# A change to a kernel

A Trainium2 kernel in Tile. Each change is traced through the code before it is run; then its result is given, and at the end why.

## The inputs

From the reference program:

~~~python
D_MODEL = 1024
BATCH = 1
SEQ = 512
DEPTH = 2
MEM_LEN = 256
N_MIXERS = 2
N_RET_LAYERS = (DEPTH + 1) // 2
N_CONV_LAYERS = DEPTH // 2
MIX_WIDTH = 2 * D_MODEL
XATTN_HEADS = 4
XATTN_WIDTH = MIX_WIDTH // 4
XATTN_HEAD_DIM = XATTN_WIDTH // XATTN_HEADS
BRANCH_WIDTH = MIX_WIDTH - XATTN_WIDTH
RET_HEADS = 8
RET_QK_DIM = D_MODEL // RET_HEADS
RET_V_DIM = BRANCH_WIDTH // RET_HEADS
CHUNK = 128
CONV_WIDTH = 31
ROPE_BASE = 10000.0
EPS = 1e-6
RET_IN_WIDTH = 2 * D_MODEL + BRANCH_WIDTH + XATTN_WIDTH + MIX_WIDTH
CONV_IN_WIDTH = 2 * BRANCH_WIDTH + XATTN_WIDTH + MIX_WIDTH
kernel_name = "hybrid_retention_conformer_memxattn"
_drawn_inputs = setup_inputs
def setup_inputs(seed: int = 0) -> dict:
    key = jax.random.key(seed)
    ks = jax.random.split(key, 20)
    f32 = jnp.float32
    nrm = lambda k, shape, scale: jax.random.normal(k, shape, f32) * scale
    x = jax.random.normal(ks[0], (BATCH, SEQ, D_MODEL), f32)
    mem = jax.random.normal(ks[1], (BATCH, MEM_LEN, D_MODEL), f32)
    offset = jax.random.randint(ks[2], (BATCH, 1), 0, 1024, dtype=jnp.int32)
    positions = offset + jnp.arange(SEQ, dtype=jnp.int32)[None, :]
    return {
        "x": x,
        "mem": mem,
        "positions": positions,
        "mem_norm_g": 1.0 + nrm(ks[3], (D_MODEL,), 0.02),
        "w_mem_kv": nrm(ks[4], (D_MODEL, 2 * XATTN_WIDTH), D_MODEL ** -0.5),
        "norm_pre_g": 1.0 + nrm(ks[5], (DEPTH, D_MODEL), 0.02),
        "norm_post_g": 1.0 + nrm(ks[6], (DEPTH, D_MODEL), 0.02),
        "ret_w_in": nrm(ks[7], (N_RET_LAYERS, D_MODEL, RET_IN_WIDTH), D_MODEL ** -0.5),
        "ret_w_out": nrm(ks[8], (N_RET_LAYERS, MIX_WIDTH, D_MODEL), MIX_WIDTH ** -0.5),
        "conv_w_in": nrm(ks[9], (N_CONV_LAYERS, D_MODEL, CONV_IN_WIDTH), D_MODEL ** -0.5),
        "conv_dw_w": nrm(ks[10], (N_CONV_LAYERS, CONV_WIDTH, BRANCH_WIDTH), CONV_WIDTH ** -0.5),
        "conv_dw_b": nrm(ks[11], (N_CONV_LAYERS, BRANCH_WIDTH), 0.02),
        "conv_ln_g": 1.0 + nrm(ks[12], (N_CONV_LAYERS, BRANCH_WIDTH), 0.02),
        "conv_ln_b": nrm(ks[13], (N_CONV_LAYERS, BRANCH_WIDTH), 0.02),
        "conv_w_out": nrm(ks[14], (N_CONV_LAYERS, MIX_WIDTH, D_MODEL), MIX_WIDTH ** -0.5),
    }
def setup_inputs(seed=0):
    import zlib
    import numpy as np
    out = dict(_drawn_inputs(seed))
    spreads = {}
    factors = {'mem_norm_g': 8.0,
     'norm_post_g': 2.702,
     'conv_ln_g': 27.524,
     'conv_ln_b': 27.15,
     'conv_dw_b': 3.322}
    for name, (base, spread) in spreads.items():
        noise = np.random.default_rng([zlib.crc32(name.encode()), seed]).standard_normal(out[name].shape)
        drawn = base * np.exp(spread * noise) if base else spread * noise
        out[name] = __import__('jax').numpy.asarray(drawn.astype(out[name].dtype))
    for name, factor in factors.items():
        out[name] = (out[name] * factor).astype(out[name].dtype)
    return out
~~~

## The kernel

This version passes the check below. Parts that the changes do not touch are left out, as marked.

~~~python
import math
from contextlib import ExitStack
import numpy as np
import concourse.bass as bass
import concourse.tile as tile
from concourse import mybir
from concourse._compat import with_exitstack
F32 = mybir.dt.float32
F32R = mybir.dt.float32r
I32 = mybir.dt.int32
AF = mybir.ActivationFunctionType
ALU = mybir.AluOpType
AX = mybir.AxisListType
PSUM = bass.MemoryType.PSUM
DRAM = bass.MemoryType.DRAM
P = 128
S = 512
NT = S // P
D = 1024
KD = D // P
M = 256
NH = 8
DK = 128
DV = 192
XH = 4
BW = 1536
NB = BW // P
CW = 31
EPS = 1e-6
SCALE = 1.0 / math.sqrt(128.0)
G = 512
GAMMA_LOG = np.log1p(-np.exp2(-5.0 - np.arange(NH, dtype=np.float64)))
CHUNK_DECAY = [float(np.exp(P * g)) for g in GAMMA_LOG]
WARM = 10
DBG = 1
RATE = (2.0, 2.0, 2.0, 2.0, 2.0, 2.0, 2.2, 2.2, 2.0, 2.0)
XA = {0: (0, 7, 13), 1: (4, 11, 19), 2: (9, 17, 25), 3: (15, 23, 30)}
LN = (28, 12, 14, 0, 3)
MAGIC = 12582912.0
TWO_PI = 2.0 * math.pi
def _bits(v, step):
    return round(v / step) * step
PI1 = _bits(TWO_PI, 2.0**-12)
PI2 = _bits(TWO_PI - PI1, 2.0**-24)
PI3 = TWO_PI - PI1 - PI2
def _turns(p):
    from fractions import Fraction
    one = 1 << 260
    def atan_inv(n):
        t = one // n
        s, k, sign = t, 3, -1
        while t:
            t //= n * n
            s += sign * (t // k)
            sign, k = -sign, k + 2
        return s
    pi = 4 * (4 * atan_inv(5) - atan_inv(239))
    f = Fraction((1 << p) * one, 2 * pi)
    f -= f.__floor__()
    if f > Fraction(1, 2):
        f -= 1
    c1 = round(f * 2**12) / 2.0**12
    r = f - Fraction(c1)
    c2 = round(r * 2**24) / 2.0**24
    c3 = float(r - Fraction(c2))
    q = 2.0**-p
    return c1 * q, c2 * q, c3 * q
TA = _turns(22)
TB = _turns(12)
@with_exitstack
def trunk(ctx, tc, x, mem, pos, g_cols, w_mem, post_g, w0, w1, dw_w, dw_b,
          ln_g, ln_b, c_mask, c_xi, c_zeta, c_inv, c_eye, out):
    nc = tc.nc
    ET = mybir.EngineType
    ctx.enter_context(tc.manual_schedule(
        engines={ET.PE, ET.Activation, ET.DVE, ET.Pool, ET.SP}))
    gp = ctx.enter_context(tc.tile_pool(name="gp", bufs=1))
    ps = ctx.enter_context(tc.tile_pool(name="ps", bufs=1, space=PSUM))
    dp = ctx.enter_context(tc.tile_pool(name="dp", bufs=1, space=DRAM))
    uid = [0]
    def nm(s):
        uid[0] += 1
        return f"{s}_{uid[0]}"
    def mm_ps():
        return ps.tile([P, 512], F32, tag="mm", bufs=4, name=nm("mm"))
    def tp_ps():
        return ps.tile([P, 512], F32, tag="tp", bufs=2, name=nm("tp"))
    def acc_ps():
        return ps.tile([P, 512], F32, tag="acc", bufs=2, name=nm("acc"))
    def big(dt, shape):
        return gp.tile(shape, dt, tag="big", bufs=8, name=nm("big"))
    def w4(shape=(P, D), dt=F32):
        return gp.tile(list(shape), dt, tag="w4", bufs=4, name=nm("w4"))
    def tiny(shape):
        return gp.tile(shape, F32, tag="tiny", bufs=32, name=nm("tiny"))
    ident = gp.tile([P, P], F32, name="ident")
    ones = gp.tile([P, P], F32, name="ones")
    nhalf = gp.tile([P, 8], F32, name="nhalf")
    gcols = gp.tile([P, 3, KD], F32, name="gcols")
    mkT = gp.tile([P, XH, M], F32, name="mkT")
    mv = gp.tile([P, 2, XH * P], F32, name="mv")
    taps = gp.tile([P, NB, CW], F32, name="taps")
    cvec = gp.tile([P, 3, NB], F32, name="cvec")
    zeta = gp.tile([P, NH], F32, name="zeta")
    inv = gp.tile([P, 1], F32, name="inv")
    x1d = dp.tile([S, D], F32, name="x1d")
# ... lines 107 to 115 left out
    units += [w1[i] for i in range(w1.shape[0])]
    nu = len(units)
    raws, his, los = {}, {}, {}
    sent = {"dma": 0, "conv": 0, "use": 0, "ahead": 0}
    held = []
    def send(upto):
        for i in range(sent["dma"], min(upto, sent["conv"] + 3, nu)):
            raws[i] = gp.tile([P, 2, G], F32, tag="wraw", bufs=3, name=nm("wraw"))
            nc.sync.dma_start(out=raws[i], in_=units[i].rearrange("p (k c) -> p k c", k=2))
            sent["dma"] = i + 1
    def conv_units(upto):
        for i in range(sent["conv"], min(upto, nu)):
            send(i + 1)
            hi = gp.tile([P, 2, G], F32R, tag="whi", bufs=5, name=nm("whi"))
            lo = gp.tile([P, 2, G], F32R, tag="wlo", bufs=5, name=nm("wlo"))
            raw = raws.pop(i)
            if i == 0:
                for k in range(2):
                    nc.scalar.copy(out=hi[:, k], in_=raw[:, k])
                    nc.vector.tensor_tensor(out=lo[:, k], in0=raw[:, k], in1=hi[:, k].bitcast(F32),
                                            op=ALU.subtract)
            else:
                nc.scalar.copy(out=hi, in_=raw)
            if i == 0:
                pass
            elif i < 12 or 56 <= i < 72 or i in (73, 75, 119, 121) or i > 122:
                nc.vector.tensor_tensor(out=lo, in0=raw, in1=hi.bitcast(F32), op=ALU.subtract)
            else:
                for k in range(2):
                    nc.gpsimd.tensor_tensor(out=lo[:, k], in0=raw[:, k],
                                            in1=hi[:, k].bitcast(F32), op=ALU.subtract)
            his[i], los[i] = hi, lo
            sent["conv"] = i + 1
    def prefetch():
        n = sent["use"]
        base = min(held) if held else n - 1
        conv_units(min(n + sent["ahead"], base + 5))
        send(sent["conv"] + 3)
    def next_unit(hold=False):
        i = sent["use"]
        sent["use"] += 1
        if hold:
            held.append(i)
        conv_units(i + 1)
        prefetch()
        return his.pop(i), los.pop(i)
    def release():
        held.pop(0)
        prefetch()
    filler, gls = [], {}
    def step():
        filler.pop(0)[1]()
    def weave(chunks, sides=(), fill=0.0):
        at = {}
        for pos_, fn in sides:
            at.setdefault(pos_, []).append(fn)
        due = 0.0
        for i, c in enumerate(chunks):
            c()
            due += fill
            for fn in at.pop(i, ()):
                fn()
                due += fill
            if DBG and i == len(chunks) - 1: print("filler", len(filler), due)
            while filler and due >= filler[0][0] and (filler[0][2] is None or filler[0][2] in gls):
                due -= filler[0][0]
                step()
            due = min(due, 2.0)
        assert not at, at
    def split3(dst, lhs, rhs, start, stop):
        (lh, ll), (rh, rl) = lhs, rhs
        nc.tensor.matmul(dst, lh, rh, start=start, stop=False)
        nc.tensor.matmul(dst, lh, rl, start=False, stop=False)
        nc.tensor.matmul(dst, ll, rh, start=False, stop=stop)
    def proj(hT, tok_major, evac, n=S):
        cnt = n // P if tok_major else 4
        acc, unit = [], []
        def chunk(u, a):
            if not acc:
                acc.extend(mm_ps() for _ in range(cnt))
            if a == 0:
                unit[:] = next_unit()
            hi, lo = unit
            for k in range(2):
                kt = 2 * u + k
                hs = hT(kt)
                if tok_major:
                    lhs = tuple(t[:, a * P:(a + 1) * P] for t in hs)
                    split3(acc[a], lhs, (hi[:, k, :], lo[:, k, :]), kt == 0, kt == 7)
                else:
                    lhs = tuple(w[:, k, a * P:(a + 1) * P] for w in (hi, lo))
                    split3(acc[a][:, :n], lhs, hs, kt == 0, kt == 7)
            if u == 3:
                evac(a, acc[a])
        return [lambda u=u, a=a: chunk(u, a) for u in range(4) for a in range(cnt)]
    def proj_halves(hT, evac, tok_major=False):
        acc, us = [], []
        def chunk_tok(a, kh):
            if not acc:
                acc.extend(mm_ps() for _ in range(4))
            for u in (2 * kh, 2 * kh + 1):
                if len(us) <= u:
                    us.append(next_unit(True))
                for kt in (2 * u, 2 * u + 1):
                    split3(acc[a], tuple(t[:, a * P:(a + 1) * P] for t in hT(kt)),
                           tuple(w[:, kt % 2, :] for w in us[u]), kt == 0, kt == 7)
                if a == 3:
                    release()
            if kh:
                evac(a, acc[a])
        if tok_major:
            return [lambda a=a, kh=kh: chunk_tok(a, kh) for a0 in (0, 2) for kh in range(2)
                    for a in (a0, a0 + 1)]
        def chunk(f, u, a):
            if not acc:
                acc.extend(mm_ps() for _ in range(4))
            if len(us) <= u:
                us.append(next_unit(True))
            fs = slice(f * 256, (f + 1) * 256)
            for kt in (2 * u, 2 * u + 1):
                w = tuple(w[:, kt % 2, a * P:(a + 1) * P] for w in us[u])
                split3(acc[a][:, fs], w, tuple(t[:, fs] for t in hT(kt)), kt == 0, kt == 7)
            if f == 1 and u == 3:
                evac(a, acc[a])
            if f == 1 and a == 3:
                release()
        return [lambda f=f, u=u, a=a: chunk(f, u, a)
                for f in range(2) for u in range(4) for a in range(4)]
    def rstd_two(ss):
        v, w, r = tiny([P, 1]), tiny([P, 1]), tiny([P, 1])
        nc.gpsimd.tensor_scalar(out=v, in0=ss[:, 0:1], scalar1=1.0 / D, scalar2=EPS,
                                op0=ALU.mult, op1=ALU.add)
        nc.gpsimd.tensor_scalar(out=w, in0=ss[:, 1:2], scalar1=1.0 / D, scalar2=v,
                                op0=ALU.mult, op1=ALU.add)
        nc.gpsimd.tensor_tensor(out=r, in0=w, in1=nhalf[:, 0:1], op=ALU.pow)
        return r
    def rstd_of(ss, n, width):
        v = tiny([P, width])
        nc.gpsimd.tensor_scalar(out=v, in0=ss, scalar1=1.0 / n, scalar2=EPS,
                                op0=ALU.mult, op1=ALU.add)
        r = tiny([P, width])
        nc.gpsimd.tensor_tensor(out=r, in0=v, in1=nhalf[:, :width], op=ALU.pow)
        return r
    def spread(col, dg, sp):
        for t in range(NT):
            nc.vector.tensor_scalar(out=dg[:, t * P:(t + 1) * P], in0=ident,
                                    scalar1=col[:, t:t + 1], scalar2=None, op0=ALU.mult)
        nc.tensor.matmul(sp, ones, dg, start=True, stop=True)
        return sp
    def bcast(row, n):
        return row.rearrange("(o n) -> o n", o=1).broadcast_to([P, n])
    def sum_squares(xt, junk):
        ss = tiny([P, 1])
        nc.scalar.activation(out=junk, in_=xt, func=AF.Square, accum_out=ss)
        return ss
    def transp(pt, xs, kp, ts_=(0, 1)):
        for t in ts_:
            for k in range(2):
                kt = 2 * kp + k
                nc.tensor.transpose(pt[:, (2 * k + t) * P:(2 * k + t + 1) * P],
                                    xs[t][:, kt * P:(kt + 1) * P], ident)
    def split_T(pt, kp, gcol, dst):
        for k in range(2):
            kt = 2 * kp + k
            hi, lo = dst(kt)
            src = pt[:, k * 256:(k + 1) * 256]
            nc.scalar.activation(out=hi, in_=src, func=AF.Copy, scale=gcol[:, kt:kt + 1])
        for k in range(2):
            kt = 2 * kp + k
            hi, lo = dst(kt)
            src = pt[:, k * 256:(k + 1) * 256]
            nc.vector.scalar_tensor_tensor(out=lo, in0=src, scalar=gcol[:, kt:kt + 1],
                                           in1=hi.bitcast(F32), op0=ALU.mult, op1=ALU.subtract)
    def transpose_split(xs, kp, gcol, dst):
        pt = tp_ps()
        transp(pt, xs, kp)
        split_T(pt, kp, gcol, dst)
    def normed(xt):
        xn = w4()
        r = rstd_of(sum_squares(xt, xn), D, 1)
        nc.vector.tensor_scalar(out=xn, in0=xt, scalar1=r, scalar2=None, op0=ALU.mult)
        return xn
    def make_hT():
        h = [[big(F32R, [P, 4, S]) for _ in range(2)] for _ in range(2)]
        def dst(half):
            return lambda kt: tuple(h[kt // 4][i][:, kt % 4, half * 256:(half + 1) * 256]
                                    for i in range(2))
        def get(kt):
            return tuple(h[kt // 4][i][:, kt % 4, :] for i in range(2))
        return dst, get
# ... lines 306 to 315 left out
    def x_load(half):
        xt = big(F32, [P, 2, D])
        nc.sync.dma_start(out=xt, in_=x[half * 256:(half + 1) * 256, :]
                          .rearrange("(t p) d -> p t d", p=P))
        xp.append(xt)
    warm = mm_ps()
    for i in range(WARM):
# ... lines 323 to 327 left out
    def mem_rstd():
        for t in range(2):
            mr[t] = rstd_of(sum_squares(mts[t], w4()), D, 1)
    kks = {}
    def evac_k(a, acc):
        kks[a] = w4([P, G])
        nc.scalar.activation(out=kks[a], in_=acc, func=AF.Copy, scale=mr[a])
    def mk_T(a):
        pt = tp_ps()
        for h in range(XH):
            nc.tensor.transpose(pt[:, h * P:(h + 1) * P], kks[a][:, h * P:(h + 1) * P], ident)
        nc.vector.tensor_copy(out=mkT[:, :, a * P:(a + 1) * P],
                              in_=pt.rearrange("p (h n) -> p h n", h=XH))
    def evac_v(a, acc):
        nc.scalar.activation(out=mv[:, a, :], in_=acc, func=AF.Copy, scale=mr[a])
# ... lines 343 to 351 left out
    def x_norm(half):
        xs[half] = [normed(xp[half][:, t, :]) for t in range(2)]
# ... lines 354 to 358 left out
    def xattn(xq, gx, yx):
        pes, pTs = {}, {}
        def scores(t):
            mx, nb = tiny([P, XH]), tiny([P, XH])
            scs = []
            for hp in range(2):
                sc = tp_ps()
                scs.append(sc)
                for j in range(2):
                    h = 2 * hp + j
# ... lines 369 to 371 left out
                nc.vector.reduce_max(out=mx[:, hs], in_=sc.rearrange("p (a b) -> p a b", a=2),
                                     axis=AX.X)
                nc.vector.tensor_scalar(out=nb[:, hs], in0=mx[:, hs], scalar1=-SCALE, scalar2=None,
                                        op0=ALU.mult)
            pes[t] = scs, nb
        def exps(t):
            scs, nb = pes[t]
            pe, sm = w4([P, XH, M]), tiny([P, XH])
            for h in range(XH):
                nc.scalar.activation(out=pe[:, h, :],
                                     in_=scs[h // 2][:, (h % 2) * M:(h % 2 + 1) * M],
                                     func=AF.Exp, bias=nb[:, h:h + 1], scale=SCALE,
                                     accum_out=sm[:, h:h + 1])
            pes[t] = pe, sm
        def probs(t):
            pe, sm = pes[t]
            ri = tiny([P, XH])
            nc.vector.reciprocal(out=ri, in_=sm)
            for h in range(XH):
                nc.scalar.activation(out=pe[:, h, :], in_=pe[:, h, :], func=AF.Copy,
                                     scale=ri[:, h:h + 1])
            pes[t] = pe
        def p_T(t):
            pe, pT = pes.pop(t), w4([P, 2, XH, P])
            pTs[t] = pT
            for m in range(2):
                pt = tp_ps()
                for h in range(XH):
                    nc.tensor.transpose(pt[:, h * P:(h + 1) * P], pe[:, h, m * P:(m + 1) * P], ident)
                nc.scalar.copy(out=pT[:, m], in_=pt.rearrange("p (h n) -> p h n", h=XH))
        def av(t):
            pT, po = pTs.pop(t), tp_ps()
            for h in range(XH):
                for m in range(2):
                    nc.tensor.matmul(po[:, h * P:(h + 1) * P], mv[:, m, h * P:(h + 1) * P],
                                     pT[:, m, h, :], start=m == 0, stop=m == 1)
            tok = slice(t * P, (t + 1) * P)
            g = gx[:, :, tok]
            nc.vector.tensor_tensor(out=g, in0=po.rearrange("p (h n) -> p h n", h=XH), in1=g,
                                    op=ALU.mult)
            nc.scalar.copy(out=yx[0][:, :, tok], in_=g)
        def yx_lo(t):
            tok = slice(t * P, (t + 1) * P)
            nc.vector.tensor_tensor(out=yx[1][:, :, tok], in0=gx[:, :, tok],
                                    in1=yx[0][:, :, tok].bitcast(F32), op=ALU.subtract)
        def sides(at):
            out = []
            for t, (s, p, a) in at.items():
                out += [(s, scores, t), (s + 1, exps, t), (s + 3, probs, t), (p, p_T, t),
                        (a, av, t), (a + 2, yx_lo, t)]
            return [(pos_, lambda fn=fn, t=t: fn(t)) for pos_, fn, t in out]
        return sides
    def part_of(sides, n):
        return [(pos_ - 16 * n, fn) for pos_, fn in sides if pos_ // 16 == n]
    def evac_copy(dst):
        return lambda a, acc: nc.scalar.copy(out=dst[:, a, :], in_=acc)
    def evac_silu(dst):
        return lambda a, acc: nc.scalar.activation(out=dst[:, a, :], in_=acc, func=AF.Silu)
    def out_proj(yT, layer, res, finish, junk, sides, mids=()):
        gpo = gp.tile([P, D], F32, tag="gb", bufs=1, name=nm("gpo"))
        nc.sync.dma_start(out=gpo, in_=bcast(post_g[layer], D))
        ss = [tiny([P, 2]) for _ in range(NT)]
        hold, acc, w = {}, [], []
        def mms(t, j, w):
            k = j % 2
            split3(acc[t], tuple(y[:, t * P:(t + 1) * P] for y in yT(j)),
                   (w[0][:, k, :], w[1][:, k, :]), j == 0, j == 15)
        def sumsq(t, half):
            nc.scalar.activation(out=junk(), in_=acc[t], func=AF.Square,
                                 accum_out=ss[t][:, half:half + 1])
        def lead(half, u, t):
            if u == 0 and t == 0:
                acc[:] = [mm_ps() for _ in range(NT)]
            if t == 0:
                w[:] = next_unit()
            for j in (2 * u, 2 * u + 1):
                mms(t, j, w)
            if u == 7:
                if "o0" not in hold:
                    wide = gp.tile([P, 3, NT, G], F32, tag="wide", bufs=1, name=nm("o0"))
                    hold["o0"] = wide[:, 0]
                    hold["xr"] = wide[:, 1:].rearrange("p a t c -> p (a t c)") \
                                            .rearrange("p (t d) -> p t d", t=NT)
                    nc.sync.dma_start(out=hold["xr"], in_=res.rearrange("(t p) d -> p t d", p=P))
                sumsq(t, 0)
                nc.vector.tensor_tensor(out=hold["o0"][:, t, :], in0=acc[t], in1=gpo[:, :G],
                                        op=ALU.mult)
        def last(t, part):
            if t == 0:
                hold[part] = next_unit(True)
            for j in range(8 + 2 * part, 10 + 2 * part):
                mms(t, j, hold[part])
            if t == NT - 1:
                held.pop(0)
            if part < 3:
                return
# ... lines 468 to 471 left out
        def post(t):
            y, r = hold["xr"][:, t, :], hold["r", t]
            for src, cs in ((hold["o0"][:, t, :], slice(0, G)), (hold["og", t], slice(G, D))):
                nc.vector.scalar_tensor_tensor(out=y[:, cs], in0=src, scalar=r,
                                               in1=y[:, cs], op0=ALU.mult, op1=ALU.add)
            finish(t, y)
        weave([lambda u=u, t=t: lead(0, u, t) for u in range(8) for t in range(NT)], sides)
        weave([lambda u=u, t=t: lead(1, u, t) for u in range(4) for t in range(NT)])
        weave([lambda t=t, p_=p_: last(t, p_) for t in range(NT) for p_ in range(4)],
              [(4 * t + 4, lambda t=t: post(t)) for t in range(NT - 1)] + list(mids))
        return lambda: post(NT - 1)
    def split_y(dst, j, src, lo_engine):
        yh, yl = dst[0][j], dst[1][j]
        nc.scalar.copy(out=yh, in_=src)
        lo_engine.tensor_tensor(out=yl, in0=src, in1=yh.bitcast(F32), op=ALU.subtract)
    def y_pair():
        return [[t[:, j, :] for j in range(4)] for t in (big(F32R, [P, 4, S]), big(F32R, [P, 4, S]))]
    with tc.tile_pool(name="l0", bufs=1) as lp:
        def w2(tag, bufs, shape=(P, S)):
            return lp.tile(list(shape), F32, tag=tag, bufs=bufs, name=nm(tag))
        cosT = lp.tile([P, S], F32, name="cosT")
        sinT = lp.tile([P, S], F32, name="sinT")
# ... lines 494 to 497 left out
        def rope_tables():
            pool = [w4([P, 4, 256]) for _ in range(2)]
            ang, tot, a, w, sn, cs, n = (pool[i // 4][:, i % 4, :] for i in range(7))
            def ts(o, i, a, b, op0, op1):
                nc.vector.tensor_scalar(out=o, in0=i, scalar1=a, scalar2=b, op0=op0, op1=op1)
            def stt(o, i, a, j, op1=ALU.add):
                nc.vector.scalar_tensor_tensor(out=o, in0=i, scalar=a, in1=j, op0=ALU.mult, op1=op1)
            def rnd(o, i, scale):
                ts(o, i, scale, MAGIC, ALU.mult, ALU.add)
                ts(o, o, MAGIC, 1.0, ALU.subtract, ALU.mult)
            nc.vector.tensor_copy(out=ang, in_=posi)
            nc.vector.tensor_scalar(out=ang, in0=ang, scalar1=inv, scalar2=None, op0=ALU.mult)
            for i, (pw, cs_) in enumerate(((22, TA), (12, TB))):
                rnd(a, ang, 2.0**-pw)
# ... lines 512 to 516 left out
                if i == 0:
                    stt(tot, a, cs_[2], w)
                else:
                    stt(w, a, cs_[2], w)
                    nc.vector.tensor_tensor(out=tot, in0=tot, in1=w, op=ALU.add)
# ... lines 522 to 530 left out
            pi = float(np.nextafter(np.float32(math.pi), np.float32(0)))
            ts(ang, ang, pi, -pi, ALU.min, ALU.max)
            nc.scalar.activation(out=sn, in_=ang, func=AF.Sin)
            nc.scalar.activation(out=cs, in_=ang, func=AF.Sin, scale=0.5)
            nc.vector.tensor_tensor(out=cs, in0=cs, in1=cs, op=ALU.mult)
            ts(cs, cs, -2.0, 1.0, ALU.mult, ALU.add)
            for hf in range(2):
# ... lines 538 to 542 left out
                ts(sinT[64:128, tok], sn[src], -1.0, 1.0, ALU.mult, ALU.mult)
        xq, gx = big(F32, [P, XH, S]), None
        yx = None
        vb = gp.tile([P, NT, BW], F32, tag="wide", bufs=1, name="vb")
        def evac_vb(c):
            return lambda t, acc: nc.scalar.copy(out=vb[:, t, c * G:(c + 1) * G], in_=acc)
# ... lines 549 to 555 left out
        yx = [big(F32R, [P, XH, S]) for _ in range(2)]
        xa = xattn(xq, gx, yx)({0: (1, 7, 11), 1: (9, 15, 19), 2: (17, 23, 27), 3: (25, 31, 34)})
        weave(proj(hT, True, evac_vb(1)), part_of(xa, 0))
        weave(proj(hT, True, evac_vb(2)), part_of(xa, 1))
        def rope(src, tag):
            a = w2("ra", 2)
            b = w2("rb", 2)
            nc.vector.tensor_tensor(out=a, in0=src, in1=cosT, op=ALU.mult)
            nc.vector.tensor_tensor(out=b[0:64], in0=src[64:128], in1=sinT[64:128], op=ALU.mult)
            nc.vector.tensor_tensor(out=b[64:128], in0=src[0:64], in1=sinT[0:64], op=ALU.mult)
            o = w2(tag, 2)
            nc.gpsimd.tensor_tensor(out=o, in0=a, in1=b, op=ALU.add)
            return o
        qk, mxs = {}, {}
        def evac_qk(g):
            def evac(a, acc):
                qk[2 * g + a // 2, a % 2] = rope(acc, "qk"[a % 2])
            return evac
        def load_mx(g):
            mx = mxs[g] = w2("mx", 2, [P, 2, 2, P])
            for i, c in enumerate((c_mask, c_xi)):
                nc.sync.dma_start(out=mx[:, i], in_=c[:, 2 * g * P:(2 * g + 2) * P]
                                  .rearrange("p (h n) -> p h n", h=2))
        def head(h, at):
# ... lines 580 to 595 left out
            def keys():
                k = qk[h, 1]
                kp = tp_ps()
                for c in range(NT - 1):
                    cc = slice(c * P, (c + 1) * P)
                    nc.tensor.transpose(kp[:, cc], k[:, cc], ident)
                kz = hold["kz"] = w2("kz", 1, [P, 3 * P])
                nc.scalar.activation(out=kz, in_=kp[:, :3 * P], func=AF.Copy,
                                     scale=zeta[:, h:h + 1])
            def state(cs):
                st = hold.setdefault("st", [])
                up = tp_ps()
                for c in cs:
# ... lines 609 to 611 left out
                for c in cs:
                    ud = up[:, (c % 2) * 256:(c % 2) * 256 + DV]
                    s_ = lp.tile([P, DV], F32, tag="st", bufs=4, name=nm("st"))
                    if c == 0:
                        nc.vector.tensor_copy(out=s_, in_=ud)
                    else:
                        nc.vector.scalar_tensor_tensor(out=s_, in0=st[-1], scalar=CHUNK_DECAY[h],
                                                       in1=ud, op0=ALU.mult, op1=ALU.add)
                    st.append(s_)
            def outs(cs):
                if cs[0] == 0:
# ... lines 623 to 625 left out
                for c in cs:
                    od = op[:, (c % 2) * 256:(c % 2) * 256 + DV]
                    nc.tensor.matmul(od, hold["sT"][:, c, :], vb[:, c, vs], start=True, stop=c == 0)
                    if c:
                        nc.tensor.matmul(od, hold["qx"][:, c - 1, :], hold["st"][c - 1],
                                         start=False, stop=True)
                    ops.append(od)
                for c in cs:
                    bs = tiny([P, 6])
# ... lines 635 to 643 left out
            def norm():
                mvs, ops, r = hold["mvs"], hold["ops"], hold["r"]
                for c in range(NT):
                    nc.vector.tensor_scalar(out=vb[:, c, vs], in0=ops[c], scalar1=mvs[:, c, 0:1],
                                            scalar2=r[:, c:c + 1], op0=ALU.subtract, op1=ALU.mult)
            parts = ((0, score), (1, keys), (3, lambda: state((0, 1))), (4, lambda: state((2,))),
                     (5, lambda: outs((0, 1))), (6, lambda: outs((2, 3))), (7, norm))
            return [(at + pos_, fn) for pos_, fn in parts]
        def head_sides(g):
            nxt_ = [(4, lambda: load_mx(g + 1))] if g < 3 else []
            return nxt_ + head(2 * g, 1) + head(2 * g + 1, 8)
        weave(proj(hT, False, evac_qk(0)), part_of(xa, 2) + [(8, lambda: load_mx(0))])
        for g in range(1, 4):
            weave(proj(hT, False, evac_qk(g)), head_sides(g - 1))
        def evac_gate(c):
            def evac(t, acc):
                sg = w2("ra", 2)
                nc.scalar.activation(out=sg, in_=acc, func=AF.Silu)
                vv = vb[:, t, c * G:(c + 1) * G]
                nc.vector.tensor_tensor(out=vv, in0=vv, in1=sg, op=ALU.mult)
            return evac
        ym = {}
        def y_T(ct):
            def go():
                c, j = ct // 4, ct % 4
                if j == 0:
                    ym[c] = y_pair()
                pt = tp_ps()
                for t in range(NT):
                    nc.tensor.transpose(pt[:, t * P:(t + 1) * P], vb[:, t, ct * P:(ct + 1) * P],
                                        ident)
                split_y(ym[c], j, pt, nc.vector)
            return go
# ... lines 677 to 679 left out
        def yT0(j):
            if j >= 4:
                return tuple(s[j % 4] for s in ym[j // 4 - 1])
            return tuple(s[:, j, :] for s in yx)
        nxt = {}
        def fin0(t, y):
            if t == 0:
                nxt["dst"], nxt["get"] = make_hT()
            nc.sync.dma_start(out=x1d[t * P:(t + 1) * P, :], in_=y)
            nxt["y", t] = y
        def sq(t):
            y = nxt["y", t]
            nxt[t] = w4()
            ss = tiny([P, 2])
            for i in range(2):
                cs = slice(i * G, (i + 1) * G)
                nc.scalar.activation(out=nxt[t][:, cs], in_=y[:, cs], func=AF.Square,
                                     accum_out=ss[:, i:i + 1])
            nxt["r", t] = rstd_two(ss)
        def scale(t):
            nc.vector.tensor_scalar(out=nxt[t], in0=nxt["y", t], scalar1=nxt["r", t],
                                    scalar2=None, op0=ALU.mult)
        def x1_T(kp):
            transpose_split([nxt[0], nxt[1]], kp, gcols[:, 2], nxt["dst"](0))
        post3 = out_proj(yT0, 0, x, fin0, lambda: w2("ra", 2),
                         [(2 * i, y_T(4 + i)) for i in range(8)],
                         [(13 + kp, lambda kp=kp: x1_T(kp)) for kp in range(3)]
                         + [(4 * t + i, lambda t=t, f=f: f(t))
                            for t in range(3) for i, f in ((5, sq), (6, scale))])
        hT = nxt["get"]
    with tc.tile_pool(name="l1", bufs=1) as lp:
        def w2(tag, bufs, shape=(P, S)):
            return lp.tile(list(shape), F32, tag=tag, bufs=bufs, name=nm(tag))
        PR = 5
        PAD = CW - 1
        NOFFS = [[0, 0], [5, 5], [6, 6], [7, 7], [9, 9], [10, 10]]
        cy = gp.tile([P, NB, S], F32, tag="wide", bufs=1, name="cy")
        def evac_ug(g):
            keep = {}
            def evac(a, acc):
                if a % 2 == 0:
                    keep["u"] = acc
                    return
                gl = lp.tile([P, PAD + S], F32, tag="gl", bufs=8, name=nm("gl"))
                nc.gpsimd.memset(gl[:, :PAD], 0.0)
                nc.scalar.activation(out=gl[:, PAD:], in_=acc, func=AF.Sigmoid)
                nc.vector.tensor_tensor(out=gl[:, PAD:], in0=keep["u"], in1=gl[:, PAD:],
                                        op=ALU.mult)
                gls[2 * g + a // 2] = gl
            return evac
        parts, accs = {}, {}
        def product(ct, k):
            gl, tap = gls[ct], taps[:, ct, k:k + 1]
            if k == 0:
                parts[ct] = w2("part", 2)
                nc.scalar.activation(out=parts[ct], in_=gl[:, k:k + S], func=AF.Identity,
                                     scale=tap, bias=cvec[:, 0, ct:ct + 1])
                return
            pr = w2("pr", PR)
            nc.scalar.activation(out=pr, in_=gl[:, k:k + S], func=AF.Copy, scale=tap)
            nc.gpsimd.tensor_tensor(out=parts[ct], in0=parts[ct], in1=pr, op=ALU.add)
        def tap_sum(ct, k, noff):
            if k == noff:
                accs[ct] = acc_ps()
            gl, ac, tap = gls[ct], accs[ct], taps[:, ct, k:k + 1]
            o = cy[:, ct, :] if k == CW - 1 else ac
            if k == 0:
                nc.vector.tensor_scalar(out=o, in0=gl[:, k:k + S], scalar1=tap,
                                        scalar2=cvec[:, 0, ct:ct + 1], op0=ALU.mult, op1=ALU.add)
                return
            nc.vector.scalar_tensor_tensor(
                out=o, in0=gl[:, k:k + S], scalar=tap,
                in1=parts[ct] if k == noff else ac, op0=ALU.mult, op1=ALU.add)
        def products(g):
            return [(0, lambda ct=2 * g + j, k=k: product(ct, k), 2 * g + j)
                    for k in range(max(NOFFS[g])) for j in range(2) if k < NOFFS[g][j]]
        def tap_sums(g):
            return [(1, lambda ct=2 * g + j, k=k: tap_sum(ct, k, NOFFS[g][j]), 2 * g + j)
                    for k in range(CW) for j in range(2) if k >= NOFFS[g][j]]
        def merge(a, b, stop=0.9):
            out, m = [], 0
            for i, f in enumerate(a):
                out.append(f)
                while m < len(b) and (i + 1) / len(a) >= stop * (m + 1) / len(b):
                    out.append(b[m])
                    m += 1
            return out + b[m:]
        late = {}
        def x1_T2():
            late["pt"] = [tp_ps(), tp_ps(), acc_ps(), acc_ps()]
            for kp in range(4):
                transp(late["pt"][kp], [nxt[2], None], kp, (0,))
        def x1_T3():
            for kp in range(4):
                transp(late["pt"][kp], [None, nxt[3]], kp, (1,))
                split_T(late["pt"][kp], kp, gcols[:, 2], nxt["dst"](1))
        NM = NB - 4
        ln = {}
        def gather(key, tile_):
            if key not in ln:
                ln[key] = tile_
                return
            if key + "s" not in ln:
                ln[key + "s"] = w2("sum", 1)
                nc.gpsimd.tensor_tensor(out=ln[key + "s"], in0=ln[key], in1=tile_, op=ALU.add)
                return
            nc.gpsimd.tensor_tensor(out=ln[key + "s"], in0=ln[key + "s"], in1=tile_, op=ALU.add)
        summed = []
        def done(g):
            summed.append(g)
            if g < 4:
                for ct in (2 * g, 2 * g + 1):
                    gather("ysum", cy[:, ct, :])
        def shift(ct):
            z = cy[:, ct, :]
            nc.vector.tensor_tensor(out=z, in0=z, in1=ln["m0s"], op=ALU.subtract)
        def square(ct):
            sq = w2("pr", PR)
            nc.scalar.activation(out=sq, in_=cy[:, ct, :], func=AF.Square)
            return sq
        def m0_mean():
            if DBG: print("m0", len(filler), len(summed))
            while len(summed) < NM // 2:
                step()
            m0 = tp_ps()
            nc.tensor.matmul(m0, ones, ln["ysums"], start=True, stop=True)
            ln["m0s"] = w2("m0", 1)
            nc.scalar.mul(out=ln["m0s"], in_=m0, mul=1.0 / (NM * P))
            ln["sq"] = []
            at = filler.index(mark) if mark in filler else 0
            rest, tail = filler[:at], [f for f in filler[at:] if f is not mark]
            more = [f for ct in range(NM) for f in moments(ct)]
            late = moments(NM) + moments(NM + 1) + [(0, late_mean, None)]
            n = len(more) * len(rest) // (len(rest) + len(tail))
            filler[:] = merge(rest, more[:n]) + merge(tail, more[n:] + late)
        mark = (0, lambda: None, None)
        def moments(ct):
            return [(1, lambda: shift(ct), None), (0, lambda: gather("dsum", square(ct)), None)]
        def late_mean():
            ln["d2"] = w2("part", 2)
            nc.gpsimd.tensor_tensor(out=ln["d2"], in0=cy[:, NM, :], in1=cy[:, NM + 1, :],
                                    op=ALU.add)
        def proj_conv(g):
            return proj(hT, False, evac_ug(g))
        R = RATE
        sent["ahead"] = 1
        weave(proj_halves(hT, evac_ug(0)),
              [(0, lambda: x1_T(3)), (2, post3), (4, x1_T2), (5, lambda: sq(3)), (7, lambda: scale(3)), (9, x1_T3)])
        sent["ahead"] = 3
        filler.extend(tap_sums(0)[:30])
        weave(proj_conv(1), fill=R[0])
        while filler:
            step()
        filler.extend(merge(tap_sums(0)[30:], products(1)))
        filler.append((0, lambda: done(0), None))
        weave(proj_conv(2), fill=R[1])
        for g in range(1, 3):
            filler.extend(merge(tap_sums(g), products(g + 1)))
            filler.append((0, lambda g=g: done(g), None))
        xq = big(F32, [P, XH, S])
        weave(proj(hT, False, evac_copy(xq)), fill=R[2])
        weave(proj_conv(3), fill=R[3])
        weave(proj_conv(4), fill=R[4])
        for g in range(3, 4):
            filler.extend(merge(tap_sums(g), products(g + 1)))
            filler.append((0, lambda g=g: done(g), None))
        gx = big(F32, [P, XH, S])
        weave(proj(hT, False, evac_silu(gx)), fill=R[5])
        yx = [big(F32R, [P, XH, S]) for _ in range(2)]
        xa = xattn(xq, gx, yx)(XA)
        weave(proj_conv(5), part_of(xa, 0), R[6])
        filler.extend(merge(tap_sums(4), products(5)))
        filler.append(mark)
        filler.extend(tap_sums(5))
        gates = [None] * 3
        def gate(c, sides, fill):
            if c < 2:
                g = big(F32, [P, 4, S])
                gates[c] = [g[:, j, :] for j in range(4)]
            else:
                gates[c] = [lp.tile([P, PAD + S], F32, tag="gl", bufs=8, name=nm("g2"))[:, :S]
                            for _ in range(4)]
            weave(proj(hT, False, lambda a, acc: nc.scalar.activation(
                out=gates[c][a], in_=acc, func=AF.Silu)), sides, fill)
        def ln_ready():
            if DBG: print("ready", len(filler))
            while filler:
                step()
            for ct in (NB - 2, NB - 1):
                shift(ct)
                ln["sq"].append(square(ct))
            nc.vector.tensor_tensor(out=ln["d2"], in0=cy[:, NB - 2, :], in1=ln["d2"], op=ALU.add)
            nc.vector.tensor_tensor(out=ln["d2"], in0=cy[:, NB - 1, :], in1=ln["d2"], op=ALU.add)
        def ln_sums():
            el, vr = tp_ps(), tp_ps()
            for i, sq in enumerate([ln["dsums"]] + ln["sq"]):
                nc.tensor.matmul(vr[0:1, :], ones[:, 0:1], sq, start=i == 0, stop=i == 2)
            nc.tensor.matmul(el, ones, ln["d2"], start=True, stop=True)
            es = ln["es"] = w2("m0", 1)
            nc.scalar.mul(out=es, in_=el, mul=1.0 / BW)
            e2 = w2("pr", PR)
            nc.vector.scalar_tensor_tensor(out=e2[0:1, :], in0=es[0:1, :], scalar=-float(BW),
                                           in1=es[0:1, :], op0=ALU.mult, op1=ALU.mult)
            vrow = ln["vrow"] = w2("pr", PR)
            nc.vector.tensor_tensor(out=vrow[0:1, :], in0=vr[0:1, :], in1=e2[0:1, :], op=ALU.add)
            for ct in range(3):
                centre(ct)
        def centre(ct):
            z = cy[:, ct, :]
            nc.vector.tensor_tensor(out=z, in0=z, in1=ln["es"], op=ALU.subtract)
        def ln_cols():
            vcol = tp_ps()
            for t in range(NT):
                nc.tensor.matmul(vcol[:, t:t + 1], ln["vrow"][0:1, t * P:(t + 1) * P],
                                 ones[0:1, 0:1], start=True, stop=True)
            vs_ = tiny([P, NT])
            nc.vector.tensor_copy(out=vs_, in_=vcol[:, :NT])
            ln["r"] = rstd_of(vs_, BW, NT)
        def ln_spread():
            ln["rb"] = spread(ln["r"], w2("pr", PR), acc_ps())
        ym = {}
        def z_norm(ct):
            z = cy[:, ct, :]
            if ct > 2:
                centre(ct)
            nc.vector.tensor_tensor(out=z, in0=z, in1=ln["rb"], op=ALU.mult)
            nc.scalar.activation(out=z, in_=z, func=AF.Silu, scale=cvec[:, 1, ct:ct + 1],
                                 bias=cvec[:, 2, ct:ct + 1])
        def z_gate(ct):
            c, j = ct // 4, ct % 4
            z = cy[:, ct, :]
            nc.vector.tensor_tensor(out=z, in0=z, in1=gates[c][j], op=ALU.mult)
            if ct in (0, 4):
                ym[c] = y_pair()
            if ct == 8:
                lo = big(F32R, [P, 4, S])
                ym[c] = [[], [lo[:, i, :] for i in range(4)]]
            if ct >= 8:
                ym[c][0].append(lp.tile([P, PAD + S], F32R, tag="gl", bufs=8,
                                        name=nm("yh"))[:, :S])
            split_y(ym[c], j, z, nc.gpsimd)
        def z_step(ct):
            if ct < NB:
                z_norm(ct)
            if ct:
                z_gate(ct - 1)
        mean_at = [[(LN[0] - 16 * c, m0_mean)] if LN[0] // 16 == c else [] for c in range(2)]
        gate(0, part_of(xa, 1) + mean_at[0], R[7])
        gate(1, part_of(xa, 2) + mean_at[1], R[8])
        gate(2, [(LN[1], ln_ready), (LN[2], ln_sums)], R[9])
        def fin1(t, y):
            nc.sync.dma_start(out=out[t * P:(t + 1) * P, :], in_=y)
        def yT1(j):
            if j >= 4:
                return tuple(s[j % 4] for s in ym[j // 4 - 1])
            return tuple(s[:, j, :] for s in yx)
        out_proj(yT1, 1, x1d, fin1, lambda: w2("pr", PR),
                 [(LN[3], ln_cols), (LN[4], ln_spread)]
                 + [(LN[4] + (i + 1) // 2, lambda i=i: z_step(i)) for i in range(NB + 1)])()
def _units(w, cols):
    k = w.shape[0]
    g = np.ascontiguousarray(w[:, cols]) if cols is not None else w
    n = g.shape[1] // G
    return g.reshape(k // 256, 2, P, n, G).transpose(3, 0, 2, 1, 4).reshape(n * (k // 256), P, 2 * G)
def _pairs(a, b, n):
    return [c for i in range(2 * n) for base in (a, b) for c in range(base + P * i, base + P * i + P)]
def kernel(**inputs):
    import concourse.bacc as bacc
    from concourse.bass_utils import run_bass_kernel_spmd
    a = {k: np.asarray(v) for k, v in inputs.items()}
    r_ = lambda s, e: list(range(s, e))
    cols0 = (r_(2048, 2560) + r_(3584, 4096) + r_(5632, 6144) + r_(2560, 3584) + _pairs(0, 1024, 4)
             + r_(4096, 5632))
    ug = _pairs(0, 1536, 6)
    cols1 = ug[:1536] + r_(3072, 3584) + ug[1536:2560] + r_(5120, 5632) + ug[2560:] + r_(3584, 5120)
    rows = r_(1536, 2048) + r_(0, 1536)
    w0 = np.concatenate([_units(a["ret_w_in"][0], cols0), _units(a["ret_w_out"][0][rows], None)])
    w1 = np.concatenate([_units(a["conv_w_in"][0], cols1), _units(a["conv_w_out"][0][rows], None)])
    idx = np.arange(P, dtype=np.float64)
    rel = idx[None, :] - idx[:, None]
    mask = np.where(rel[:, None, :] >= 0,
                    SCALE * np.exp(np.maximum(rel, 0)[:, None, :] * GAMMA_LOG[None, :, None]), 0.0)
    xi = np.broadcast_to(np.exp((idx[None, None, :] + 1) * GAMMA_LOG[None, :, None]), (P, NH, P))
    zeta = SCALE * np.exp((P - 1 - idx[:, None]) * GAMMA_LOG[None, :])
    inv = (10000.0 ** (-np.arange(64, dtype=np.float64) / 64)).astype(np.float32)
    chan = lambda v: np.ascontiguousarray(v.reshape(NB, P).T)
    host = {
# ... lines 967 to 969 left out
        "g_cols": np.concatenate([v.reshape(KD, P).T for v in (a["mem_norm_g"], *a["norm_pre_g"])], 1),
        "w_mem": _units(a["w_mem_kv"], None),
        "post_g": a["norm_post_g"],
        "w0": w0,
# ... lines 974 to 980 left out
        "c_zeta": zeta.astype(np.float32),
        "c_inv": np.concatenate([inv, inv])[:, None],
        "c_eye": np.eye(P, dtype=np.float32),
    }
    host = {k: np.ascontiguousarray(v) for k, v in host.items()}
    nc = bacc.Bacc("TRN2", target_bir_lowering=False, num_devices=1)
    aps = [nc.dram_tensor(f"in_{k}", v.shape, mybir.dt.from_np(v.dtype), kind="ExternalInput").ap()
           for k, v in host.items()]
    o = nc.dram_tensor("out_0", (S, D), F32, kind="ExternalOutput").ap()
# ... lines 990 to 994 left out
~~~

## The check

Each version is built for the chip and then run in the instruction-level simulator with its race detector on. The run must end, and the outputs must be finite and agree with the reference within bounds. A version can fail by a data race, a semaphore race, a deadlock, NaN or inf, wrong values, a read of memory that it has not written, or a refusal by the build. The simulator fills memory that was never written with NaN and refuses most reads of bytes that still belong to an earlier tile. Tile gives a tile its slot at its first write; tiles of one tag take their slots in the order in which the code first writes them, while other ready work may be reordered; a deadlock over slots is found when the kernel is built. The race detector takes semaphore waits and drains, with what follows from them, as order. Queue order serves between TensorE's matmuls and transposes, except in the row-tile case below; on another engine it does not order a compute instruction's write after an earlier compute instruction's read, whatever the distance. It also counts as data races, when nothing orders them, two engines on one PSUM bank and 32-partition quadrant, reads included; two matmuls from different row tiles of one tiling mode into one bank and quadrant; and two Pool instructions in which different Q7 cores both read or both write the same 16 partitions, the cores being counted from each operand's start partition. A wait on an engine's compute instruction covers its earlier compute instructions. Most reads of SBUF or PSUM bytes last written under another tensor's name are refused, padding included.

## Change 1, to the kernel above

~~~diff
--- before.py
+++ after.py
@@ -35,7 +35,8 @@
 DBG = 1
 RATE = (2.0, 2.0, 2.0, 2.0, 2.0, 2.0, 2.2, 2.2, 2.0, 2.0)
 XA = {0: (0, 7, 13), 1: (4, 11, 19), 2: (9, 17, 25), 3: (15, 23, 30)}
-LN = (28, 12, 14, 0, 3)
+OFFLOAD = 0.55
+LN = (4, 12, 14, 0, 3)
 MAGIC = 12582912.0
 TWO_PI = 2.0 * math.pi
 def _bits(v, step):
@@ -162,25 +163,31 @@
     def release():
         held.pop(0)
         prefetch()
-    filler, gls = [], {}
+    filler, offload, gls, hooks = [], [], {}, []
     def step():
         filler.pop(0)[1]()
     def weave(chunks, sides=(), fill=0.0):
         at = {}
-        for pos_, fn in sides:
-            at.setdefault(pos_, []).append(fn)
-        due = 0.0
+        for pos_, fn, *cost in sides:
+            at.setdefault(pos_, []).append((fn, *cost, 0.0))
+        due = more = 0.0
         for i, c in enumerate(chunks):
             c()
             due += fill
-            for fn in at.pop(i, ()):
+            for fn, cost, *_ in at.pop(i, ()):
                 fn()
-                due += fill
+                due += fill * cost
+            for hook in hooks:
+                hook()
             if DBG and i == len(chunks) - 1: print("filler", len(filler), due)
             while filler and due >= filler[0][0] and (filler[0][2] is None or filler[0][2] in gls):
                 due -= filler[0][0]
                 step()
             due = min(due, 2.0)
+            more = min(more + OFFLOAD, 2.0) if fill else 0.0
+            while offload and more >= 1 and offload[0][2] in gls:
+                more -= 1
+                offload.pop(0)[1]()
         assert not at, at
     def split3(dst, lhs, rhs, start, stop):
         (lh, ll), (rh, rl) = lhs, rhs
@@ -417,12 +424,12 @@
         def sides(at):
             out = []
             for t, (s, p, a) in at.items():
-                out += [(s, scores, t), (s + 1, exps, t), (s + 3, probs, t), (p, p_T, t),
-                        (a, av, t), (a + 2, yx_lo, t)]
-            return [(pos_, lambda fn=fn, t=t: fn(t)) for pos_, fn, t in out]
+                out += [(s, scores, t, 1.0), (s + 1, exps, t, 0.0), (s + 3, probs, t, 0.0),
+                        (p, p_T, t, 0.7), (a, av, t, 1.3), (a + 2, yx_lo, t, 0.0)]
+            return [(pos_, lambda fn=fn, t=t: fn(t), cost) for pos_, fn, t, cost in out]
         return sides
     def part_of(sides, n):
-        return [(pos_ - 16 * n, fn) for pos_, fn in sides if pos_ // 16 == n]
+        return [(pos_ - 16 * n, fn, cost) for pos_, fn, cost in sides if pos_ // 16 == n]
     def evac_copy(dst):
         return lambda a, acc: nc.scalar.copy(out=dst[:, a, :], in_=acc)
     def evac_silu(dst):
@@ -740,6 +747,8 @@
             nc.gpsimd.tensor_tensor(out=parts[ct], in0=parts[ct], in1=pr, op=ALU.add)
         def tap_sum(ct, k, noff):
             if k == noff:
+                while any(f[2] == ct for f in offload):
+                    offload.pop(0)[1]()
                 accs[ct] = acc_ps()
             gl, ac, tap = gls[ct], accs[ct], taps[:, ct, k:k + 1]
             o = cy[:, ct, :] if k == CW - 1 else ac
@@ -784,9 +793,15 @@
                 nc.gpsimd.tensor_tensor(out=ln[key + "s"], in0=ln[key], in1=tile_, op=ALU.add)
                 return
             nc.gpsimd.tensor_tensor(out=ln[key + "s"], in0=ln[key + "s"], in1=tile_, op=ALU.add)
-        summed = []
+        summed = {}
+        def mean_hook():
+            if 3 in summed:
+                summed[3] += 1
+                if summed[3] == LN[0]:
+                    m0_mean()
+        hooks.append(mean_hook)
         def done(g):
-            summed.append(g)
+            summed[g] = 0
             if g < 4:
                 for ct in (2 * g, 2 * g + 1):
                     gather("ysum", cy[:, ct, :])
@@ -799,8 +814,6 @@
             return sq
         def m0_mean():
             if DBG: print("m0", len(filler), len(summed))
-            while len(summed) < NM // 2:
-                step()
             m0 = tp_ps()
             nc.tensor.matmul(m0, ones, ln["ysums"], start=True, stop=True)
             ln["m0s"] = w2("m0", 1)
@@ -826,31 +839,24 @@
         weave(proj_halves(hT, evac_ug(0)),
               [(0, lambda: x1_T(3)), (2, post3), (4, x1_T2), (5, lambda: sq(3)), (7, lambda: scale(3)), (9, x1_T3)])
         sent["ahead"] = 3
-        filler.extend(tap_sums(0)[:30])
+        for g in range(6):
+            offload.extend(products(g))
+            filler.extend(tap_sums(g))
+            if g < 4:
+                filler.append((0, lambda g=g: done(g), None))
+            if g == 4:
+                filler.append(mark)
         weave(proj_conv(1), fill=R[0])
-        while filler:
-            step()
-        filler.extend(merge(tap_sums(0)[30:], products(1)))
-        filler.append((0, lambda: done(0), None))
         weave(proj_conv(2), fill=R[1])
-        for g in range(1, 3):
-            filler.extend(merge(tap_sums(g), products(g + 1)))
-            filler.append((0, lambda g=g: done(g), None))
         xq = big(F32, [P, XH, S])
         weave(proj(hT, False, evac_copy(xq)), fill=R[2])
         weave(proj_conv(3), fill=R[3])
         weave(proj_conv(4), fill=R[4])
-        for g in range(3, 4):
-            filler.extend(merge(tap_sums(g), products(g + 1)))
-            filler.append((0, lambda g=g: done(g), None))
         gx = big(F32, [P, XH, S])
         weave(proj(hT, False, evac_silu(gx)), fill=R[5])
         yx = [big(F32R, [P, XH, S]) for _ in range(2)]
         xa = xattn(xq, gx, yx)(XA)
         weave(proj_conv(5), part_of(xa, 0), R[6])
-        filler.extend(merge(tap_sums(4), products(5)))
-        filler.append(mark)
-        filler.extend(tap_sums(5))
         gates = [None] * 3
         def gate(c, sides, fill):
             if c < 2:
@@ -923,9 +929,8 @@
                 z_norm(ct)
             if ct:
                 z_gate(ct - 1)
-        mean_at = [[(LN[0] - 16 * c, m0_mean)] if LN[0] // 16 == c else [] for c in range(2)]
-        gate(0, part_of(xa, 1) + mean_at[0], R[7])
-        gate(1, part_of(xa, 2) + mean_at[1], R[8])
+        gate(0, part_of(xa, 1), R[7])
+        gate(1, part_of(xa, 2), R[8])
         gate(2, [(LN[1], ln_ready), (LN[2], ln_sums)], R[9])
         def fin1(t, y):
             nc.sync.dma_start(out=out[t * P:(t + 1) * P, :], in_=y)
~~~

### Trace

1. The diff, hunk by hunk.
   - Constants: `OFFLOAD = 0.55` is new, and `LN[0]` goes from 28 (a position) to 4 (a count of chunks).
   - `weave`: adds lists `offload` and `hooks` and a per-side cost. A second budget `more` pops `offload` after the filler loop.
   - `xattn` sides and `part_of`: these carry a third element, the cost.
   - `tap_sum`: when `k == noff`, flushes `offload` until no entry for that `ct` remains, then takes `accs[ct]` (tag "acc", 2 slots).
   - `summed` becomes a dict, and `mean_hook` calls `m0_mean` (tag "tp", "m0"). The wait loop inside `m0_mean` is removed.
   - Main body: `products(g)` goes to `offload` and `tap_sums(g)` to `filler`, all at once. The interleaving by `merge` and the `while filler: step()` after `proj_conv(1)` are gone. Tags "part" (2 slots), "pr" (5) and "gl" (8) are touched.
   - Gates: the `mean_at` sides are removed.

2. Unpacking in `weave`. `for pos_, fn, *cost in sides` with two elements gives `(fn, 0.0)`. With three it gives `(fn, cost, 0.0)`, and `for fn, cost, *_` takes the second element either way. `part_of` is applied only to `xattn` results. In layer 0 `part_of(xa, 2) + [(8, lambda: load_mx(0))]` mixes 3-tuples and 2-tuples, which both unpack. In layer 0 `fill` is 0, `offload` is empty, and `hooks` is empty. This closes.

3. Contents of the lists. `tap_sums(0)`: NOFFS [0, 0], 31·2 = 62 entries of cost 1, then `done(0)` of cost 0. `tap_sums(1)`: 26·2 = 52, whose first entries are `tap_sum(2, 5)` and `tap_sum(3, 5)`. `products(0)` is empty. `products(1)` has 10 entries in the order (2,0), (3,0), (2,1), (3,1), … (3,4). `products(2)` begins (4,0), (5,0).

4. `proj_conv(1)`, 16 chunks, `fill` 2.0, no sides. Each chunk gives two filler steps: 32 of the 62 taps of group 0. `evac_ug(1)` sets `gls[2]` at chunk 13 (u = 3, a = 1) and `gls[3]` at chunk 15. `more` rises to its cap 2.0 by chunk 3. At chunk 13, product (2,0) pops and `more` is 1.0; the head is then ct 3, not in `gls`. Chunk 14 gives 1.55. Chunk 15 gives 2.0, so (3,0) and (2,1) pop. Three products of group 1 are out and seven remain. `parts[2]` and `parts[3]` now hold both slots of `parts[ct] = w2("part", 2)`.

5. `proj_conv(2)`, `due` and `more` start at 0. The filler takes 2 per chunk, so chunks 0 to 14 take 30 taps and reach 62. After chunk 14 `done(0)` runs at cost 0 with `due` 0. `tap_sum(2, 5)` needs `due >= 1`, so it comes out at chunk 15.
   The offload budget after each chunk: c0 0.55; c1 1.10, pop 1; c3 1.20, pop 2; c5 1.30, pop 3; c7 1.40, pop 4; c9 1.50, pop 5; c10 1.05, pop 6; c12 1.15, pop 7, leaving 0.15; c13 0.70; c14 1.25, pop 8.
   The seven pops to chunk 12 exhaust group 1. Pop 8 is product (4,0). Is it gated? `offload[0][2] in gls` asks for `gls[4]`, set at chunk 13 of this weave. So it is emitted at the end of chunk 14.

6. What product (4,0) needs. `parts[ct] = w2("part", 2)` is the third tile of a two-slot tag, first written by `nc.scalar.activation(out=parts[ct], …, func=AF.Identity, …)`. It needs the slot of `parts[2]` back, or at best `parts[3]`. The last reader of `parts[2]` is `in1=parts[ct] if k == noff else ac` in `tap_sum(2, 5)`, a VectorE instruction emitted one chunk later. For `parts[3]` it is `tap_sum(3, 5)`, later still. Neither slot can be released before chunk 15's filler.

7. Is that only a wait, or a cycle? Between the two in code order stands chunk 15's `c()`: `split3`, then `evac` for a = 3. It emits `nc.scalar.activation(out=gl[:, PAD:], in_=acc, func=AF.Sigmoid)` for `gls[5]`, then `nc.vector.tensor_tensor(out=gl[:, PAD:], in0=keep["u"], in1=gl[:, PAD:], …)`. Only afterwards does `tap_sum(2, 5)` go out. The kernel opens `tc.manual_schedule(engines={ET.PE, ET.Activation, ET.DVE, ET.Pool, ET.SP})`, so the code order is evidently the order on both engines. The Trainium skill's PSUM page states that ScalarE and VectorE queues are strict FIFO.
   - ScalarE: product (4,0) stands before Sigmoid(5).
   - VectorE: the multiply of gl 5 stands before `tap_sum(2, 5)`.
   - The multiply needs Sigmoid(5); `tap_sum(2, 5)` must release the slot for product (4,0).
   The four edges form a closed ring.

8. Does anything break the ring? The new guard `while any(f[2] == ct for f in offload): offload.pop(0)[1]()` only forces a group's own products out before its first tap. It does not hold the next group's products back. In the version before, `merge(tap_sums(g), products(g + 1))` put the first product of the next group after several taps. For `tap_sums(1)` with 12 products, 0.9/12·52 = 3.9, so the first product came after the fourth tap, past both readers of `parts`. That protection went with the removed lines. A scheduler free to lift Sigmoid(5) over the blocked product would escape, but manual scheduling is declared for exactly these engines.

9. Remaining places, briefly.
   - "gl": tile 8 reuses the slot of gl 0 in `proj_conv(4)`, the fifth weave. Group 0's taps are all emitted in the second weave, so this closes.
   - "pr": each tile is read by the Pool add emitted directly after it, so slots turn over.
   - `m0_mean`: `mean_hook` waits until `done(3)` has run, so all four `gather` calls for groups 0 to 3 precede the matmul on `ln["ysums"]`. It fires once, when the counter equals 4. `mark` is either still in `filler` or handled by `at = 0`.
   - Missing products: `tap_sum(ct, noff)` flushes them first and its `gls[ct]` gate holds, so no stale `parts` is read.

10. Weighing. The values and ranges close; the "part" tag does not. Product (4,0) claims a third slot one chunk before the readers that free the first two, and an evacuation crossing ScalarE to VectorE lies between them. With in-order engines this is a certain slot deadlock, met when the kernel is built, ahead of any numeric check. The remaining doubt is how strictly the manual schedule keeps code order. The forecast is a deadlock.

Verdict before the run: it deadlocks (chance of passing: 14 in 100).

### Result

The version deadlocked.

~~~text
DeadlockException: Deadlock detected!
Tile wraw_764_4268 (needed by I-4269, InstDMACopy from kernel.py::125) is waiting for a slot of tag 'wraw' of pool 'gp' (bufs=3); all of that tag's slots are held by wraw_739_4117, wraw_744_4162, wraw_749_4207.
Tile mm_760_4261 (needed by I-4288, InstMatmult from kernel.py::194) is waiting for a slot of tag 'mm' of pool 'ps' (bufs=4); all of that tag's slots are held by mm_730_4065, mm_731_4066, mm_758_4259, mm_759_4260.
Tile part_753_4242 (needed by I-4243, InstActivation from kernel.py::742) is waiting for a slot of tag 'part' of pool 'l1' (bufs=2); all of that tag's slots are held by part_724_4036, part_726_4058.
If the tiles on a line above must be live at the same time, raise bufs= for their tag or give some of them another tag.
  line 995, in kernel: with tile.TileContext(nc, schedule_with_timeline_sim=True) as tc:
~~~

## Trying a fix

Steps 5 to 8 found this. part_753 at line 742 is `parts[4]` of product (4,0); part_724 and part_726 are `parts[2]` and `parts[3]`, whose first taps come later. The wraw_764 and mm_760 lines queue behind that ring. The offload loop must hold a product until `tap_sum` of `ct - 2`.

~~~diff
--- before.py
+++ after.py
@@ -186,5 +186,5 @@
             due = min(due, 2.0)
             more = min(more + OFFLOAD, 2.0) if fill else 0.0
-            while offload and more >= 1 and offload[0][2] in gls:
+            while offload and more >= 1 and offload[0][2] in gls and offload[0][2] - 2 in accs:
                 more -= 1
                 offload.pop(0)[1]()
~~~

`accs[ct - 2]` is set directly before the only VectorE read of `parts[ct - 2]`, so every third "part" tile now follows its release; product (4,0) moves to chunk 15. The flush in `tap_sum` runs after the previous group's taps. A hidden fault could lie in `m0_mean`: by count it fires at chunk 11 of `proj_conv(5)`, after `exps(2)` at chunk 10, so two "tp" slots are free. That count is the main doubt, and a small one. Chance of passing: 88 in 100.

The patched version passed the check.

The run confirms that the patched line removes the ring, and that the pacing of `m0_mean` brought no second fault; it was not run on a chip. The patch cures the fault for the check. It gives up only an early issue that two "part" slots could not serve: product (4,0) comes one chunk later. `late_mean` takes a "part" tile outside the guard, but the merge puts it behind the first taps of group 5, so it needs no mending.

## Why change 1 failed

The deciding rule comes from the message and the code: a tile that must reuse a slot cannot be written while the readers that free the slot are ordered behind it on engines kept in code order. `offload[0][2] in gls` tests only that the product's input exists, not that a "part" slot is free. Before the change, `merge(tap_sums(g), products(g + 1))` placed each group's first product after both readers of the previous group's `parts`.

On a chip. The build stops while the instructions are being ordered, so no program exists and nothing reaches a chip.

The trace in hindsight. Steps 5 to 7 decided it. The budgets, the 62 and 52 taps and the 3.9 recount correctly.

Step 9 is false where it says of "pr" that "each tile is read by the Pool add emitted directly after it". The first `square` tile is only stored by `ln[key] = tile_` and read at the next `gather`; the two in `ln["sq"]` go to matmuls in `ln_sums`. Step 9 also miscounts "all four `gather` calls for groups 0 to 3": `done` makes two for each group, so there are eight. Its words that group 0's taps "are all emitted in the second weave" are false too: by steps 4 and 5, 32 of the 62 go out in the first weave and 30 in the second, which is still ahead of gl 8. It leaves out where `m0_mean` falls among the "tp" tiles of `xattn`, which the forecast of the try counts. None of this touched the verdict.

The result settles step 10's doubt: the declared order of the engines was not loosened to escape the ring.

To carry over. When producers and consumers of a small slot tag are moved from one merged list to two independently paced lists, run the pacing by hand and check that the first write of tile n + bufs is emitted after the last reader of tile n. If it comes earlier, look whether that reader stands behind the write on the same in-order engine, or whether work lying between them crosses the same in-order engines.
